# A change to a kernel

A Trainium2 kernel in raw Bass. Each change is traced through the code before it is run; then its result is given, and at the end why.

## The inputs

From the reference program:

~~~python
D_MODEL = 1024
BATCH = 1
SEQ = 256
DEPTH = 2
N_MIXERS = 2
N_RET = (DEPTH + 1) // 2
N_LRU = DEPTH // 2
RET_HEADS = D_MODEL // 256
RET_DK = 256
RET_DV = 2 * RET_DK
RET_QK_W = RET_HEADS * RET_DK
RET_V_W = RET_HEADS * RET_DV
RET_CHUNK = 128
ROPE_BASE = 10000.0
LRU_WIDTH = 1536
LRU_BLOCK = 256
LRU_BLOCKS = LRU_WIDTH // LRU_BLOCK
LRU_CONV = 4
LRU_C = 8.0
D_FF = ((8 * D_MODEL // 3 + 255) // 256) * 256
NORM_EPS = 1e-6
DEPTH_2 = 1
GRID_W = 64
CTX_LEN = 256
D_SSD = D_MODEL
SSD_HEADDIM = 64
SSD_HEADS = D_SSD // SSD_HEADDIM
SSD_GROUPS = 4
SSD_HEADS_PER_GROUP = SSD_HEADS // SSD_GROUPS
SSD_STATE = 128
CONV_W = 5
CHUNK = 128
CONV_DIM = D_SSD + 2 * SSD_GROUPS * SSD_STATE
D_FOURIER = D_MODEL // 2
FOURIER_GROUPS = 4
FOURIER_CH = D_FOURIER // FOURIER_GROUPS
D_MIX = D_SSD + D_FOURIER
D_PROJ = D_SSD + CONV_DIM + 2 * SSD_HEADS + D_FOURIER
N_EXPERT_GROUPS = 4
EXPERTS_PER_GROUP = 8
N_EXPERTS = N_EXPERT_GROUPS * EXPERTS_PER_GROUP
TOP_K_INNER = 2
def setup_inputs(seed=0):
    out = dict(first_inputs(seed))
    for name, value in second_inputs(seed + 1).items():
        if name != "x":
            out[name + "_2"] = value
    return out
def setup_inputs(seed=0):
    import zlib
    import numpy as np
    out = dict(_drawn_inputs(seed))
    spreads = {}
    factors = {'lru_gate_b': 14.461,
     'ctx_2': 4.232,
     'norm1_2': 2.885,
     'conv_b_2': 8.0,
     'd_skip_2': 200.0,
     'ssd_norm_2': 3.546,
     'b_rg_2': 21.957,
     'b_re_2': 18.345,
     'norm2_2': 3.251}
    for name, (base, spread) in spreads.items():
        noise = np.random.default_rng([zlib.crc32(name.encode()), seed]).standard_normal(out[name].shape)
        drawn = base * np.exp(spread * noise) if base else spread * noise
        out[name] = jnp.asarray(drawn.astype(out[name].dtype))
    for name, factor in factors.items():
        out[name] = (out[name] * factor).astype(out[name].dtype)
    return out
~~~

## The kernel

This version passes the check below. Parts that the changes do not touch are left out, as marked.

~~~python
from contextlib import ExitStack
import numpy as np
import concourse.bass as bass
from concourse import mybir
F32 = mybir.dt.float32
F32R = mybir.dt.float32r
I32 = mybir.dt.int32
ALU = mybir.AluOpType
ACT = mybir.ActivationFunctionType
AX_X = mybir.AxisListType.X
P = 128
T = 256
D = 1024
KD = D // P
EPS = 1e-6
HEADS, DK, DV = 4, 256, 512
KV = HEADS * DV // P
# ... lines 18 to 21 left out
FF = 2816
KF = FF // P
SH, SP_, SG_, SN = 16, 64, 4, 128
KX, KB = D // P, SG_ * SN // P
# ... lines 26 to 33 left out
UNIT = 4096
BPU = UNIT // P
BPC = 8
CHUNK = BPC * P
SPLIT = 3
# ... lines 39 to 44 stand in the diff
_VEC = [("norm_g", 8 * KD), ("lconv_w", LCONV * KL), ("lconv_b", KL), ("lgate_b", 2 * KL), ("a_param", KL),
        ("b_mod", 6 * KD), ("norm1", KD), ("conv_w", CONV * 16), ("conv_b", 16), ("d_skip", KD), ("ssd_norm", KD),
        ("norm2", KD), ("final", KD), ("c", 2 * KD), ("b_route", NG + NE), ("dt_bias", 1), ("a_log", 1),
        ("eps", 1), ("desc", NJ), ("forward", 1), ("backward", 1), ("fold", 2)]
# ... lines 49 to 53 left out
STREAM = [("ret_g", 0, 4), ("ret_v", 0, 4), ("ret_q", 0, 2), ("ret_k", 0, 2), ("mod", 0, 1), ("ret_out", 0, 4),
          ("mod", 1, 2), ("ffn_in0", 0, 11), ("ffn_out0", 0, 6), ("mod", 3, 2), ("lru_u", 0, 3), ("lru_y", 0, 3),
          ("lru_gate", 0, 1), ("mod", 5, 1), ("lru_gate", 1, 1), ("mod", 6, 2), ("lru_out", 0, 3), ("mod", 8, 2), ("ffn_in1", 0, 11),
          ("ffn_out1", 0, 6), ("mod", 10, 2), ("ssd_b", 0, 1), ("ssd_xs", 0, 2), ("ssd_c", 0, 1), ("ssd_f", 0, 1),
          ("ssd_z", 0, 2), ("mix_out", 0, 3)]
# ... lines 59 to 71 left out
CHUNK_AT, _n = {}, 0
# ... lines 73 to 77 left out
    CHUNK_AT[_name] = _n, _blocks_of // BPC
# ... lines 79 to 81 left out
CHUNK_UNIT = [(UNIT_AT["ssd_b" if _name == "ctx_b" else _name, _i * BPC // BPU + (_name == "lru_out")], _i * BPC % BPU * P) for _name, (_f, _c) in CHUNK_AT.items()
# ... lines 83 to 86 left out
TILE, _seq = {}, []
def _tiles(name, n):
    _seq.extend((name, i) for i in range(n))
_tiles("g", 8)
_tiles("v", 8)
_tiles("q", 4)
_tiles("k", 4)
def _mod(*units):
    _seq.extend(("mod", i) for i in units)
for _kind, _h in (("s", 0), ("s", 1), ("o", 0), ("s", 2), ("o", 1), ("t", 0), ("s", 3), ("o", 2), ("t", 1), ("o", 3),
                  ("mod", 0), ("t", 2), ("t", 3)):
    if _kind == "mod":
# ... lines 99 to 108 stand in the diff
for _i in range(KL):
    if _i == KL // 2:
        _mod(5)
    _seq.append(("lru_gate", _i))
_mod(6, 7)
# ... lines 114 to 120 stand in the diff
_tiles("ssd_dt", 1)
for _m in range(KX):
    _seq.append(("ssd_xs", _m))
# ... lines 124 to 127 left out
_tiles("ssd_c", KB // 2)
_tiles("ssd_f", 2)
# ... lines 130 to 146 left out
for _kind, _i in head_order():
    if _kind == "states":
        _tiles("state", SG_)
    else:
        _seq.append((_kind, _i))
_tiles("mix_out", 4)
_tiles("route", 1)
_tiles("t_tok", 4)
# ... lines 155 to 162 stand in the diff
        def sb(name, shape, dt=F32):
            x = ctx.enter_context(nc.sbuf_tensor(name, shape, dt))
            base[name] = nc.sbuf_base - 4 * int(np.prod(shape[1:]))
            return x
        def over(of, off, name, *dims):
            return nc.alloc_sbuf_tensor_at(name, [P, *dims], F32R, offset=base[of] + 4 * off)
# ... lines 169 to 173 left out
        X = sb("X", [P, KD, T])
# ... lines 175 to 189 left out
        HM = sb("HM", [P, 2 * KD, T])
        SQ = sb("SQ", [P, KD, T])
        work = sb("work", [P, 13888])
        H, M = HM[:, 0:KD, :], HM[:, KD:2 * KD, :]
# ... lines 194 to 197 left out
        def cut(v, *dims):
            if len(dims) == 1:
                return v
            if len(dims) == 2:
                return v.rearrange("p (a b) -> p a b", b=dims[1])
            return v.rearrange("p (a b c) -> p a b c", b=dims[1], c=dims[2])
        def at(off, *dims, of=None):
            return cut((work if of is None else of)[:, off:off + int(np.prod(dims))], *dims)
        def col(name, i=0, n=1, rows=P):
            return vec[0:rows, VOFF[name][0] + i:VOFF[name][0] + i + n]
        q, k, v, sg = at(0, HEADS * 2, T), at(2048, HEADS * 2, T), at(4096, 2, HEADS * DV), at(8192, KV, T)
# ... lines 209 to 212 left out
        omv = at(48, 8, 2, of=small)
        rtok = small[:, 80:82]
        osd, ors = small[:, 64:72], small[:, 72:80]
        rcos, rsin = cst[:, 0:512], cst[:, 512:1024]
        decay = at(1024, HEADS, 384, of=flat_cst)
        in_hi, in_lo = over("HM", KD * T, "in_hi", KD, T), over("SQ", 0, "in_lo", KD, T)
        hid_hi, hid_lo = over("work", 0, "hid_hi", KF, T), over("work", KF * T, "hid_lo", KF, T)
# ... lines 220 to 225 stand in the diff
            return (n - MIX0) % SPLIT if n >= MIX0 else n % SPLIT
        def part_hi(n):
            return w_hi[set_of(n)]
        def part_lo(n):
            return w_lo[set_of(n)]
# ... lines 231 to 239 left out
        go_hi, go_lo = over("work", 0, "go_hi", KL, T), over("work", 9256, "go_lo", KL, T)
        def r_tiles(i, n=1):
            return M[:, i:i + n, :] if i < KD else lr_tail[:, i - KD:i - KD + n, :]
# ... lines 243 to 293 left out
        bank_full = [sem(f"bank_full{i}") for i in range(ROT)]
        bank_read = [sem(f"bank_read{i}") for i in range(ROT)]
# ... lines 296 to 305 left out
        def bank(t):
            return ps[:, t % ROT, :]
        def down_bank(col, cols):
            return (4, 5, 0, 1)[col // cols]
        def await_room(pe, t):
            if t >= ROT:
                pe.wait_ge(bank_read[t % ROT], t // ROT)
        def await_full(eng, t):
            eng.wait_ge(bank_full[t % ROT], t // ROT + 1)
        def await_read(eng, t):
            eng.wait_ge(bank_read[t % ROT], t // ROT + 1)
        def chunks_by(name, j):
            first, count = CHUNK_AT[name]
            if name == "ret_v":
                return first + 4 * (j + 1) + 2
            if name == "ret_out" or name.startswith("ffn_out"):
                return min(first + -(-2 * (j + 1) * (KV if name == "ret_out" else KF) // BPC) + 2, CHUNK_AT["mix_out"][0])
            if name in OUTER and j < 4:
                return first + 10 + j // 2
            upto = first + 2 * (j + 1) + 2
            return min(upto, first + count) if name == "lru_y" else upto
        def await_unit(eng, u):
            if u:
                eng.wait_ge(slot_full[SLOT[u]], 16 * (TURN[u] + (SLOT[u] != 0)))
# ... lines 330 to 335 stand in the diff
        def await_norm(eng, n):
            kind, i = NORMS[n]
            if kind == "ffn":
                await_read(eng, TILE[f"ffn_in{i}", KF - 1])
# ... lines 340 to 349 left out
        def _(sp):
# ... lines 351 to 359 left out
            for u in range(1, DENSE):
                if TURN[u]:
                    sp.wait_ge(slot_used[SLOT[u]], TURN[u])
                if u == DENSE - 1:
                    await_full(sp, TILE["state", SG_ - 1])
# ... lines 365 to 380 left out
            for n in range(RING):
                if EXPERT_SLOT[n] == PART_SLOT:
                    sp.wait_ge(s["h_ready"], KD)
                    first = 0
# ... lines 385 to 408 left out
        def _(pool):
            steps = [0]
            def settle(x):
                x.then_inc(s["pool_step"], 1)
                steps[0] += 1
                pool.wait_ge(s["pool_step"], steps[0])
# ... lines 415 to 454 left out
            await_full(pool, TILE["ssd_xs", KX - 1])
            pool.dma_start(cst[:, 0:2048], a["ssd_cst"]).then_inc(s["ld_ssd"], 16)
            pool.dma_start(wr[1], a["wroute"][:, 4:8, :]).then_inc(s["ld_route"], 16)
            await_full(pool, TILE["ssd_z", 3])
            for h in range(SH):
                await_read(pool, TILE["row", h])
                if h >= 4:
                    await_full(pool, TILE["y", h // 2 - 2])
                cg = c_lat[:, h // 4:h // 4 + 1, :].to_broadcast([P, 2, T])
                pool.tensor_tensor(out=cut(ce_at[h % 4], 2, T), in0=cut(act2[:, h % 2, :], 2, T), in1=cg, op=ALU.mult).then_inc(
# ... lines 465 to 468 left out
            pool.tensor_tensor(out=SQ[:, 0, :], in0=SQ[:, 0, :], in1=SQ[:, 1, :], op=ALU.add).then_inc(s["sum_ready"], 1)
        @block.tensor
        def _(pe):
            left = []
            def weights(name, i):
                u = UNIT_AT[name, i]
                await_unit(pe, u)
                if u:
                    left.append(slot_used[SLOT[u - 1]])
                return ring[SLOT[u]]
            def mm(o, l, r, start, stop, inc=None):
                i = pe.matmul(o, l, r, start=start, stop=stop)
                if left:
                    assert inc is None
                    i.then_inc(left.pop(), 1)
                elif inc is not None:
                    i.then_inc(inc, 1)
                return i
            def gemm(name, tile, mtiles, ktiles, src, ready=None, cols=T, per=2, first_block=0, first_tile=0):
                for m in range(mtiles):
                    t = TILE[tile, first_tile + m // per]
                    if m % per == 0:
                        await_room(pe, t)
                    for c in range(ktiles):
# ... lines 493 to 497 left out
                        last = c == ktiles - 1 and (m % per == per - 1 or m == mtiles - 1)
# ... lines 499 to 503 left out
            def chunk_begin(n):
                pe.wait_ge(s["w_lo_ready"], n + 1)
                chunk_end()
                behind[0] = True
# ... lines 508 to 511 left out
            def split_gemm(name, mtiles, ktiles, hi, lo, ready=None, tile=None, first_m=0, unit=weights):
                for m in range(first_m, mtiles):
                    t = TILE[tile or name, m // 2]
                    if m % 2 == 0:
                        await_room(pe, t)
                    for c in range(ktiles):
                        b = m * ktiles + c
                        if b % BPU == 0:
                            unit(name, b // BPU)
                        n = CHUNK_AT[name][0] + b // BPC
                        if b % BPC == 0:
                            chunk_begin(n)
                        if m == 0 and ready is not None:
                            ready(c)
                        wh, wl = (w[:, b % BPC * P:(b % BPC + 1) * P] for w in (part_hi(n), part_lo(n)))
                        o = bank(t)[:, (m % 2) * T:(m % 2 + 1) * T]
                        mm(o, wh, hi[:, c, :], c == 0, False)
# ... lines 529 to 534 stand in the diff
                    if c * BPC % BPU == 0 and (i or c):
                        weights(name, c * BPC // BPU)
                    chunk_begin(n)
                    pe.wait_ge(s["in_lo_ready"], KD * i + c + 1)
                    for m in range(BPC):
                        t = TILE["g" if name == "ret_g" else name, m // 2]
                        if c == 0 and m % 2 == 0:
                            await_room(pe, t)
                        wh, wl = (w[:, m * P:(m + 1) * P] for w in (part_hi(n), part_lo(n)))
                        o = bank(t)[:, (m % 2) * T:(m % 2 + 1) * T]
                        mm(o, wh, in_hi[:, c, :], c == 0 and m % 2 == 0, False)
                        mm(o, wh, in_lo[:, c, :], False, False)
                        mm(o, wl, in_hi[:, c, :], False, c == KD - 1 and m % 2 == 1,
                           bank_full[t % ROT] if c == KD - 1 and m % 2 == 1 else None)
                    after(c)
            def mod_rows(i):
# ... lines 551 to 554 left out
                await_room(pe, t)
# ... lines 556 to 574 left out
            def output_sums(i):
                pe.wait_ge(s["osum_ready"], i + 1)
                mm(ps[:, STAT, 0:T], ones[:, :], SQ[:, 0, :], True, False)
                pe.wait_ge(s["osq_ready"], 4 * i + 4)
# ... lines 579 to 595 left out
            def turned(t, srcs, last=True):
                for n, src in enumerate(srcs):
                    i = pe.transpose(bank(t)[:, n * P:(n + 1) * P], src, ident[:, :])
                i.then_inc(bank_full[t % ROT], 1)
# ... lines 600 to 606 left out
            for h in range(HEADS):
                t = TILE["v", 2 * h]
                await_room(pe, t)
                await_room(pe, t + 1)
                for c in range(KD):
# ... lines 612 to 616 left out
                    wh, wl = (w[:, c % 2 * 512:(c % 2 + 1) * 512] for w in (part_hi(n), part_lo(n)))
# ... lines 618 to 624 left out
            def scores(h):
                t = TILE[f"s{h}", 0]
                await_room(pe, t)
# ... lines 628 to 633 left out
            def values(h):
# ... lines 635 to 637 left out
                await_room(pe, t0)
                mm(bank(t0), sT[:, h % 2, 0:P], v[:, 0, h * DV:(h + 1) * DV], True, True, bank_full[t0 % ROT])
                await_room(pe, t1)
                mm(bank(t1), sT[:, h % 2, P:T], v[:, 0, h * DV:(h + 1) * DV], True, False)
                mm(bank(t1), sT[:, h % 2, T:T + P], v[:, 1, h * DV:(h + 1) * DV], False, True, bank_full[t1 % ROT])
            def turn_head(h):
                for tau in range(2):
                    t = TILE[f"t{h}", tau]
                    await_room(pe, t)
                    await_read(pe, TILE[f"o{h}", tau])
                    turned(t, [on[:, (2 * h + tau) % 4, c * P:(c + 1) * P] for c in range(4)])
            pe.wait_ge(s["ld_glob"], 48)
            for step, h in ((scores, 0), (scores, 1), (values, 0), (scores, 2), (values, 1), (turn_head, 0), (scores, 3),
# ... lines 651 to 657 stand in the diff
                if layer:
# ... lines 659 to 666 stand in the diff
            split_gemm("lru_y", KL, KD, in_hi, in_lo)
            chunk_end()
            for n in range(KL // 2):
                if n % 3 == 0:
                    w = weights("lru_gate", n // 3)
                pe.wait_ge(s["uc_ready"], 2 * n + 2)
                for gate in range(2):
                    t = TILE["lru_gate", 2 * n + gate]
                    await_room(pe, t)
                    for m in range(2):
                        for c in range(2):
                            b = ((n % 3) * 2 + gate) * 4 + m * 2 + c
                            mm(bank(t)[:, m * T:(m + 1) * T], w[:, b * P:(b + 1) * P], uc[:, 2 * n + c, :], c == 0,
                               c == 1, bank_full[t % ROT] if m == 1 and c == 1 else None)
# ... lines 681 to 687 left out
            for m in range(0, KD, 2):
                await_room(pe, TILE["lru_out", m // 2])
            for n in range(3):
# ... lines 691 to 695 left out
                for b in range(4 * KD):
# ... lines 697 to 705 left out
                    wh, wl = (x[:, b % BPC * P:(b % BPC + 1) * P] for x in (part_hi(ch), part_lo(ch)))
                    last = n == 2 and c == 3 and m % 2 == 1
# ... lines 708 to 736 left out
            def both(m):
                t, n = TILE["ssd_xs", m], CHUNK_AT["ssd_xs"][0] + m
                await_room(pe, t)
# ... lines 740 to 744 left out
                if m == 0:
                    for c in range(KD):
                        wh, wl = (w[:, c * P:(c + 1) * P] for w in (part_hi(n), part_lo(n)))
# ... lines 748 to 750 left out
                    for c in range(KD):
                        pe.wait_ge(s["in_lo_ready"], KD * 4 + c + 1)
                        wh, wl = (w[:, c * P:(c + 1) * P] for w in (part_hi(n), part_lo(n)))
# ... lines 754 to 758 left out
                for c in range(KD):
                    wh, wl = (w[:, c * P:(c + 1) * P] for w in (part_hi(n), part_lo(n)))
# ... lines 761 to 766 left out
            def turn(m):
                pe.wait_ge(s["wt_ready"], KB // 2 + m + 1)
                t = TILE["turn", m]
                await_room(pe, t)
                x = xs_both(m)
                turned(t, [x[:, n, tau * P:(tau + 1) * P] for n in range(2) for tau in range(2)])
            def turn_b(j):
                pe.wait_ge(s["wt_ready"], j + 1)
                t = TILE["turn_b", j]
                await_room(pe, t)
                turned(t, [b_ctx[:, 2 * j + n, tau * P:(tau + 1) * P] for tau in range(2) for n in range(2)])
            await_room(pe, TILE["ssd_dt", 0])
# ... lines 779 to 794 left out
            def dft_in(g):
                t = TILE["dft", 3 * g]
                await_room(pe, t)
# ... lines 798 to 802 left out
            def dft_tokens(g):
                t = TILE["dft", 3 * g + 1]
                await_room(pe, t)
# ... lines 806 to 810 left out
            def dft_out(g):
                t = TILE["dft", 3 * g + 2]
                await_room(pe, t)
# ... lines 814 to 825 left out
            await_room(pe, t)
# ... lines 827 to 830 left out
            i.then_inc(bank_full[t % ROT], 1)
# ... lines 832 to 838 left out
            await_room(pe, t)
# ... lines 840 to 851 left out
            def carried_states():
# ... lines 853 to 856 left out
                for g in range(SG_):
                    t = TILE["state", g]
                    await_room(pe, t)
# ... lines 860 to 870 left out
            for kind, i in head_order():
# ... lines 872 to 875 left out
                elif kind == "cb":
                    t = TILE["cb", i]
                    await_room(pe, t)
# ... lines 879 to 881 left out
                elif kind == "row":
                    t = TILE["row", i]
                    await_room(pe, t)
# ... lines 885 to 890 left out
                else:
                    t = TILE["y", i]
                    await_room(pe, t)
# ... lines 894 to 915 left out
            def logits(j):
                t = TILE["route", 0]
                await_read(pe, TILE["mix_out", j])
                for tau in range(2):
                    for c in (2 * j, 2 * j + 1):
                        last = tau == 1 and c == KD - 1
                        mm(bank(t)[:, tau * 64:tau * 64 + NG + NE], X[:, c, tau * P:(tau + 1) * P], wr[c // 4][:, c % 4, :],
                           tau == 0 and c == 0, last, bank_full[t % ROT] if last else None)
            for j in range(4):
                await_room(pe, TILE["mix_out", j])
            await_room(pe, TILE["route", 0])
            n_outer = KD * (FG + 2)
            for b in range(KD * (KX + FG)):
                c, m = ((KX + b // KD) % (KX + FG), b % KD) if b < n_outer else (2 + (b - n_outer) % 6, (b - n_outer) // 6)
                t = TILE["mix_out", m // 2]
                if b == 0:
                    await_unit(pe, UNIT_AT["mix_out", 0])
# ... lines 933 to 939 left out
                wh, wl = (w[:, b % BPC * P:(b % BPC + 1) * P] for w in (part_hi(n), part_lo(n)))
# ... lines 941 to 946 left out
                last = c == KX - 1 and m % 2 == 1
# ... lines 948 to 962 left out
            for half in range(2):
                for tau in range(2):
                    tt = TILE["t_tok", 2 * half + tau]
                    await_room(pe, tt)
                    turned(tt, [X[:, 4 * half + c, tau * P:(tau + 1) * P] for c in range(4)])
            t = TILE["route", 1]
            await_room(pe, t)
# ... lines 970 to 997 left out
            await_read(pe, TILE["route", 0])
            await_read(pe, TILE["route", 1])
# ... lines 1000 to 1008 left out
            with pe.Fori(0, n_rounds) as r:
                def four_pairs(b, begin, end=False):
                    turns = r * (EXPERT_UNITS // BODY) + b
                    for n in range(4):
                        pair, tp, par = turns * 4 + n, n // 2, n % 2
                        first, second = begin and n == 0, begin and n == 1
# ... lines 1015 to 1093 left out
        def _(act):
            steps = [0]
            def fn(o, i, f, inc=None, **kw):
                x = act.activation(o, i, f, **kw)
                if inc is not None:
                    x.then_inc(inc, 1)
                return x
            def settle(x):
                x.then_inc(s["act_step"], 1)
                steps[0] += 1
                act.wait_ge(s["act_step"], steps[0])
            def read(t, o, f=ACT.Copy, cols=512, **kw):
                await_full(act, t)
                fn(o, bank(t)[:, 0:cols], f, bank_read[t % ROT], **kw)
            def pairs(v, j):
                return v[:, 2 * j:2 * j + 2, :].rearrange("p a b -> p (a b)")
            def squares(src, ready):
                for j in range(4):
                    ready(j)
                    fn(pairs(SQ, j), pairs(src, j), ACT.Square, s["sq_ready"])
            def load_norm_tables():
                act.preload_act_table_set(NORM_TABLES)
            def inv_rms(n, bk=STAT, loaded=False):
                if not loaded:
                    load_norm_tables()
                act.wait_ge(s["stats_full"], n + 1)
                if n:
                    await_norm(act, n - 1)
# ... lines 1122 to 1128 stand in the diff
                if i:
                    inv_rms(2 * i - 1, loaded=True)
                    mixer_last(OUTPUTS[i - 1])
                for j in range(4):
# ... lines 1133 to 1140 left out
                    fn(pairs(sq2, j), pairs(X, j), ACT.Square, s["sq_ready"])
                    if i:
                        weights_hi(first + j + 3)
                for u in units:
                    mod_read(u)
                weights_hi(first + KD)
                inv_rms(2 * i, loaded=i > 0)
            def mod_read(i):
                if i >= 2:
                    act.wait_ge(s["mod_full"], i - 1)
# ... lines 1151 to 1161 stand in the diff
                        fn(pairs(M, j), bank(t), ACT.Copy, bank_read[t % ROT])
            def x_after(i):
                return lambda j: act.wait_ge(s["x_ready"], KD * i + 2 * j + 2)
            chunk = [0]
            def weights_hi(upto):
                for n in range(chunk[0], upto):
# ... lines 1168 to 1174 left out
                    if n == MIX0:
                        await_full(act, TILE["ssd_z", 3])
                    if n == MIX0 + 2:
                        await_full(act, TILE["y", KX - 1])
# ... lines 1179 to 1232 left out
            def ffn(layer):
                for j in range(KF // 2):
# ... lines 1235 to 1240 left out
                    await_read(act, TILE[f"ffn_in{layer}", 2 * j])
# ... lines 1242 to 1250 left out
            for j in range(KL // 2):
                t = TILE["lru_u", j]
                weights_hi(chunks_by("lru_u", j))
                await_full(act, t)
# ... lines 1255 to 1269 left out
            def gate_tiles(n):
                for gate in range(2):
                    t = TILE["lru_gate", 2 * n + gate]
                    await_full(act, t)
# ... lines 1274 to 1330 left out
            def center(t, dsts, kinds):
                await_full(act, t)
# ... lines 1333 to 1335 left out
            def center_both(m):
                t = TILE["ssd_xs", m]
                await_full(act, t)
# ... lines 1339 to 1345 left out
            def turned_b(j):
                t = TILE["turn_b", j]
                await_full(act, t)
                fn(b_tok[:, :, 2 * j * P:(2 * j + 2) * P], cut(bank(t), 2, 2 * P), ACT.Copy, bank_read[t % ROT])
            def turned_tile(m):
                t = TILE["turn", m]
                await_full(act, t)
# ... lines 1353 to 1427 left out
            def dft_out(g):
                t = TILE["dft", 3 * g + 2]
                await_full(act, t)
                if g == 0:
                    await_full(act, TILE["ssd_z", 1])
# ... lines 1433 to 1455 left out
            for h in range(SH):
# ... lines 1457 to 1461 left out
                await_full(act, t)
                if h >= 4:
                    await_full(act, TILE["y", h // 2 - 2])
# ... lines 1465 to 1492 left out
            for j in range(4):
                weights_hi(min(CHUNKS, MIX0 + 10 + j))
                await_read(act, TILE["mix_out", j])
# ... lines 1496 to 1498 left out
            def token_rows(j):
                t = TILE["t_tok", j]
                await_full(act, t)
# ... lines 1502 to 1547 left out
        def _(dve):
            steps = [0]
            def settle(x):
                x.then_inc(s["dve_step"], 1)
                steps[0] += 1
                dve.wait_ge(s["dve_step"], steps[0])
            def tt(o, x, y, op, inc=None):
                i = dve.tensor_tensor(out=o, in0=x, in1=y, op=op)
                if inc is not None:
                    i.then_inc(inc, 1)
                return i
# ... lines 1559 to 1568 left out
            MUL, ADD, SUB, MAX, EQ = ALU.mult, ALU.add, ALU.subtract, ALU.max, ALU.is_equal
# ... lines 1570 to 1582 left out
            def weights_lo(upto):
                for n in range(chunk[0], upto):
                    u, lo = CHUNK_UNIT[n]
                    dve.wait_ge(s["w_hi_ready"], n + 1)
                    tt(part_lo(n)[:, :], ring[SLOT[u]][:, lo:lo + CHUNK], part_hi(n)[:, :].bitcast(F32), SUB,
                       s["w_lo_ready"])
                chunk[0] = max(chunk[0], upto)
# ... lines 1590 to 1597 left out
            def output_squares(i, lo):
                for j in (1, 2):
                    lo(j)
# ... lines 1601 to 1606 stand in the diff
            def residual_of(i, c):
                stt(X[:, c, :], M[:, c, :], gain_of(2 * i + 1)(c), X[:, c, :], MUL, ADD, s["x_ready"])
            def residual(i, j):
# ... lines 1610 to 1614 left out
            def next_input(i, name):
                first = CHUNK_AT[name][0]
                dve.wait_ge(s["rstd_ready"], 2 * i)
                settle(tt(M[:, 0, :], M[:, 0, :], rstd[:, :], MUL))
                residual_of(i - 1, 0)
                settle(tt(M[:, 1, :], M[:, 1, :], rstd[:, :], MUL))
                remainder(i, 0)
                residual_of(i - 1, 1)
                for j in range(4):
# ... lines 1624 to 1630 stand in the diff
                        remainder(i, 2 * j)
                    remainder(i, 2 * j + 1)
                    if j:
                        weights_lo(first + (0, 3, 5, 6)[j])
                for j in range(1, 4):
                    dve.wait_ge(s["sq_ready"], 4 * i + j + 1)
                    settle(tt(sq2[:, 0:2, :], sq2[:, 0:2, :], sq2[:, 2 * j:2 * j + 2, :], ADD))
                tt(sq2[:, 0, :], sq2[:, 0, :], sq2[:, 1, :], ADD, s["sum_ready"])
                weights_lo(first + KD)
# ... lines 1640 to 1653 left out
            for j in range(8):
# ... lines 1655 to 1657 left out
                await_full(dve, t)
# ... lines 1659 to 1677 left out
            for kind, dst in (("q", q), ("k", k)):
                for h in range(HEADS):
                    t = TILE[kind, h]
                    weights_lo(chunks_by(f"ret_{kind}", h))
                    await_full(dve, t)
# ... lines 1683 to 1689 left out
            def decayed(h):
                t = TILE[f"s{h}", 0]
                await_full(dve, t)
                tt(sT[:, h % 2, :], bank(t)[:, 0:384], decay[:, h, :], MUL, bank_read[t % ROT])
            def head_norm(h):
                for tau in range(2):
                    j, t = 2 * h + tau, TILE[f"o{h}", tau]
                    await_full(dve, t)
                    settle(dve.bn_stats(ost[:, j, :], bank(t)))
                    dve.bn_aggr(omv[:, j, :], ost[:, j, :]).then_inc(s["omv_ready"], 1)
                for tau in range(2):
# ... lines 1701 to 1703 left out
                    ts(on[:, j % 4, :], bank(t), omv[:, j, 0:1], SUB, ors[:, j:j + 1], MUL, bank_read[t % ROT])
            def gated(h):
                for tau in range(2):
                    t = TILE[f"t{h}", tau]
                    await_full(dve, t)
# ... lines 1709 to 1711 left out
                    tt(g4, g4, cut(bank(t), 4, P), MUL, bank_read[t % ROT])
            def gate_lo(h):
                for tau in range(2):
                    t = TILE[f"t{h}", tau]
                    dve.wait_ge(s["gate_hi"], 2 * h + tau + 1)
                    hi, lo = (x[:, 4 * h:4 * h + 4, tau * P:(tau + 1) * P] for x in (sg_hi, sg_lo))
                    tt(lo, sg[:, 4 * h:4 * h + 4, tau * P:(tau + 1) * P], hi.bitcast(F32), SUB, s["gate_lo"])
            for step, h in ((decayed, 0), (decayed, 1), (head_norm, 0), (decayed, 2), (head_norm, 1), (gated, 0),
# ... lines 1720 to 1727 stand in the diff
                return tt(mod[:, lo:hi, :], ps[:, MODB, 2 * lo:2 * hi].rearrange("p (a b) -> p a b", b=2), bm, ADD)
            def modulation():
                settle(modulated(0, 5 * KD))
                for n, (part, which, gain) in enumerate(((4, 0, "norm2"), (1, 0, "norm1"), (1, 1, "norm1"))):
                    stt(coef[:, 2 - n, :], mod[:, part * KD:(part + 1) * KD, which], 1.0, col(gain, 0, KD), ADD, MUL,
                        s["coef_ready"] if n == 2 else None)
            def ffn(layer):
                for j in range(KF // 2):
                    tg, tu = TILE[f"ffn_in{layer}", 2 * j], TILE[f"ffn_in{layer}", 2 * j + 1]
                    hid, hi = cut(act2[:, j % 2, :], 2, T), hid_hi[:, 2 * j:2 * j + 2, :]
                    weights_lo(chunks_by(f"ffn_in{layer}", 2 * j))
                    if layer and j == 2:
                        modulation()
                    if layer and j == 5:
                        dve.wait_ge(s["ctx_dev"], 1)
                        dve.reciprocal(lnb, lnb).then_inc(s["ctx_rstd"], 1)
                    if j == 0:
                        dve.wait_ge(s["mod_full"], 3 if layer == 0 else 10)
                        dve.wait_ge(s["rstd_ready"], 4 * layer + 3)
                    await_full(dve, tg)
                    tt(hid, cut(bank(tg), 2, T), rstd2, MUL, bank_read[tg % ROT])
                    weights_lo(chunks_by(f"ffn_in{layer}", 2 * j + 1))
                    await_full(dve, tu)
                    tt(scaled_up, cut(bank(tu), 2, T), rstd2, MUL, bank_read[tu % ROT])
                    await_read(dve, tu)
                    dve.wait_ge(s["silu_ready"], KF // 2 * layer + j + 1)
# ... lines 1754 to 1761 stand in the diff
            first, count = CHUNK_AT["lru_u"][0], CHUNK_AT["lru_u"][1] + CHUNK_AT["lru_y"][1]
            for i in range(KL):
                weights_lo(first + min(count, 10 + (5 * i + 4) // 4))
                dve.wait_ge(s["tap_ready"], i + 1)
                wk = [col("lconv_w", kk * KL + i) for kk in range(LCONV)]
                for kk in range(1, LCONV):
                    x = stt(uc[:, i, :], upad[:, i, kk:kk + T], wk[kk], uc[:, i, :], MUL, ADD,
# ... lines 1769 to 1773 left out
            def arguments(k):
                await_read(dve, TILE["lru_gate", 4 * k + 1])
                await_read(dve, TILE["lru_gate", 4 * k + 3])
                settle(stt(four(li, k), four(li, k), 1.0, four(uc, k), ADD, MUL))
# ... lines 1778 to 1812 left out
            def taps(t, dsts, srcs, kinds, step=None):
                order = [kk for kk in range(CONV) if kk != CPAD]
                for kk in order if step is None else order[step:step + 1]:
                    d = kk - CPAD
                    lo, hi = max(0, -d), T - max(0, d)
                    for n, (o, x, m) in enumerate(zip(dsts, srcs, kinds)):
                        o2 = o[..., lo:hi]
                        last = kk == order[-1] and n == len(dsts) - 1
                        i = stt(o2, x[..., lo + d:hi + d], col("conv_w", kk * 16 + m), o2, MUL, ADD,
                                bank_read[t % ROT] if last else None)
# ... lines 1823 to 1825 left out
            def taps_both(m):
# ... lines 1827 to 1829 left out
                taps(t, [xs_both(m)], [cut(bank(t), 2, T)], [m])
            def taps_two(name, v, j, first, step=None):
                if not step:
                    centers[0] += 2
                    dve.wait_ge(s["center_ready"], centers[0])
                t = TILE[name, j]
                taps(t, [v[:, 2 * j + n, :] for n in range(2)], [bank(t)[:, n * T:(n + 1) * T] for n in range(2)],
# ... lines 1837 to 1843 stand in the diff
                    weights_lo(s0 + 3)
            weights_lo(s0 + 4)
            dve.wait_ge(s["wdt_hi_ready"], 1)
            tt(wdt_lo[:, :, :], wdt[:, :, :], wdt_hi[:, :, :].bitcast(F32), SUB, s["wdt_lo_ready"])
# ... lines 1848 to 1850 left out
            normed(8, lambda c: X[:, c, :], lambda c: SQ[:, c, :])
            for c in range(KD):
# ... lines 1853 to 1855 left out
                tt(in_lo[:, c, :], SQ[:, c, :], in_hi[:, c, :].bitcast(F32), SUB, s["in_lo_ready"])
# ... lines 1857 to 1861 left out
            for m in range(KX):
                taps_both(m)
                weights_lo(s0 + 8 + m)
                if m == 1:
                    await_full(dve, t_dt)
# ... lines 1867 to 1910 left out
            await_full(dve, t)
            dve.tensor_copy(tok6[:, :, :].rearrange("p a b -> p (a b)"), bank(t)[:, 0:6 * ND]).then_inc(bank_read[t % ROT], 1)
# ... lines 1913 to 1921 left out
            await_full(dve, t)
# ... lines 1923 to 1937 left out
            def y_out(pair):
                t = TILE["y", pair]
                await_full(dve, t)
# ... lines 1941 to 1947 left out
            def masked(g):
                t = TILE["cb", g]
                await_full(dve, t)
# ... lines 1951 to 1957 left out
            def clamped(h):
                t = TILE["row", h]
                await_full(dve, t)
                if h >= 4:
                    await_full(dve, TILE["y", h // 2 - 2])
# ... lines 1963 to 1968 left out
            await_full(dve, TILE["ssd_z", 3])
# ... lines 1970 to 1999 left out
            for j in range(4):
                t = TILE["mix_out", j]
                weights_lo(min(CHUNKS, MIX0 + 10 + j))
                await_full(dve, t)
# ... lines 2004 to 2008 left out
            await_full(dve, t)
# ... lines 2010 to 2062 left out
            await_full(dve, t)
# ... lines 2064 to 2122 left out
            with dve.Fori(0, n_rounds) as r:
                def four_pairs(b, begin=False, end=False):
                    turns = r * (EXPERT_UNITS // BODY) + b
                    for n in range(4):
# ... lines 2127 to 2136 left out
                        dve.tensor_reduce(gcol[:, par, :], weighted, AX_X, ADD).then_inc(s["gcol_ready"], 1)
                        ts(SGt[:, par, :], weighted, 0.0, ALU.is_gt, inc=s["sc_free"])
                        last = end and n == 3
# ... lines 2140 to 2177 left out
def _outer_blocks(w, tiles=None):
# ... lines 2179 to 2182 left out
    first = x[:, :BPC].transpose(0, 2, 1, 3)
# ... lines 2184 to 2227 left out
    one = {n: np.asarray(x) for n, x in i.items()}
# ... lines 2229 to 2253 left out
    for layer in range(2):
# ... lines 2255 to 2305 left out
~~~

## The check

Each version is built for the chip and then run in the instruction-level simulator with its race detector on. The run must end, and the outputs must be finite and agree with the reference within bounds. A version can fail by a data race, a semaphore race, a deadlock, NaN or inf, wrong values, a read of memory that it has not written, or a refusal by the build. The simulator fills memory that was never written with NaN and refuses most reads of bytes that still belong to an earlier tile.

## Change 1, to the kernel above

~~~diff
--- before.py
+++ after.py
@@ -39,6 +39,7 @@
 RING = 6
 ROT = 6
 STAT, MODB = 6, 7
+WIDE = 6
 STRIP = 32
 MODS = 12
 NORM_TABLES = "natural_log_exp_and_others"
@@ -99,10 +100,10 @@
         _mod(_h)
     else:
         _tiles(f"{_kind}{_h}", 1 if _kind == "s" else 2)
-_tiles("ret_out", 4)
+_tiles("ret_out", WIDE + 1)
 _mod(1, 2)
 _tiles("ffn_in0", 2 * KF // 2)
-_tiles("ffn_out0", 4)
+_tiles("ffn_out0", WIDE + 1)
 _mod(3, 4)
 _tiles("lru_u", KL // 2)
 _tiles("lru_y", KL // 2)
@@ -114,7 +115,7 @@
 _tiles("lru_out", 4)
 _mod(8, 9)
 _tiles("ffn_in1", 2 * KF // 2)
-_tiles("ffn_out1", 4)
+_tiles("ffn_out1", WIDE + 1)
 _mod(10, 11)
 TURN_LAG = 2
 _tiles("ctx_b", KB // 2)
@@ -155,8 +156,7 @@
 _seq.append(("route", 1))
 for _n, _item in enumerate(_seq):
     TILE[_item] = _n
-GATHER0 = [TILE["route", 1] % ROT, ROT - TILE["route", 1] % ROT]
-assert GATHER0 in ([2, 4], [4, 2])
+GATHER0 = {4: [4, 2], 2: [2, 4], 1: [1, 3], 0: [0, 2]}[TILE["route", 1] % ROT]
 def two_blocks(nc, a, out):
     ctx = ExitStack()
     with ctx:
@@ -220,6 +220,8 @@
         w_at = [("ring5", 0), ("ring5", 2 * CHUNK), ("HM", 0)]
         w_hi = [over(of, off, f"w_hi{n}", CHUNK) for n, (of, off) in enumerate(w_at)]
         w_lo = [over(of, off + CHUNK, f"w_lo{n}", CHUNK) for n, (of, off) in enumerate(w_at)]
+        hid_both = over("work", 0, "hid_both", 2, KF, T)
+        sg_both = over("work", 0, "sg_both", 3, KV, T)
         sg_hi, sg_lo = over("work", 0, "sg_hi", KV, T), over("work", 8192, "sg_lo", KV, T)
         MIX0 = CHUNK_AT["mix_out"][0]
         def set_of(n):
@@ -330,6 +332,8 @@
             else:
                 for j in range(4):
                     eng.wait_ge(first_in[j], 16)
+        def last_tile(name):
+            return 3 if name == "lru_out" else WIDE
         OUTPUTS = ("ret_out", "ffn_out0", "lru_out", "ffn_out1")
         NORMS = [("ret", 0), ("x", 0), ("ffn", 0), ("x", 1), ("lru", 0), ("x", 2), ("ffn", 1), ("x", 3), ("v", 0), ("h", 0),
                  ("h", 1)]
@@ -529,6 +533,31 @@
                         mm(o, wh, lo[:, c, :], False, False)
                         mm(o, wl, hi[:, c, :], False, c == ktiles - 1,
                            bank_full[t % ROT] if c == ktiles - 1 and m % 2 == 1 else None)
+            def wide_gemm(name, ktiles, both, ready):
+                for m in range(KD):
+                    t = TILE[name, min(m, WIDE)]
+                    if m <= WIDE:
+                        await_room(pe, t)
+                    for c in range(ktiles):
+                        b = m * ktiles + c
+                        if b % BPU == 0:
+                            weights(name, b // BPU)
+                        n = CHUNK_AT[name][0] + b // BPC
+                        if b % BPC == 0:
+                            chunk_begin(n)
+                        if m == 0:
+                            ready(c)
+                        wh, wl = (w[:, b % BPC * P:(b % BPC + 1) * P] for w in (part_hi(n), part_lo(n)))
+                        x = both[:, :, c, :]
+                        last = c == ktiles - 1
+                        if m < WIDE:
+                            mm(cut(bank(t), 2, T), wh, x, c == 0, False)
+                            mm(bank(t)[:, 0:T], wl, x[:, 0, :], False, last, bank_full[t % ROT] if last else None)
+                            continue
+                        o = bank(t)[:, m % 2 * T:(m % 2 + 1) * T]
+                        mm(o, wh, x[:, 0, :], c == 0, False)
+                        mm(o, wh, x[:, 1, :], False, False)
+                        mm(o, wl, x[:, 0, :], False, last, bank_full[t % ROT] if last and m % 2 else None)
             def outer_gemm(name, i, after):
                 for c in range(KD):
                     n = CHUNK_AT[name][0] + c
@@ -651,7 +680,7 @@
                             (values, 2), (turn_head, 1), (values, 3), (mod_rows, 0), (turn_head, 2), (mod_cols, 0),
                             (turn_head, 3)):
                 step(h)
-            split_gemm("ret_out", KD, KV, sg_hi, sg_lo, lambda c: pe.wait_ge(s["gate_lo"], 2 * (c // 4 + 1)))
+            wide_gemm("ret_out", KV, sg_both[:, 0:3:2], lambda c: pe.wait_ge(s["gate_lo"], 2 * (c // 4 + 1)))
             next_input(1, "ffn_in0", (1, 2))
             def ffn(layer):
                 split_gemm(f"ffn_in{layer}", 14, KD, in_hi, in_lo, first_m=BPC)
@@ -659,8 +688,8 @@
                     pe.wait_ge(s["ctx_sum"], 1)
                     mm(ps[:, STAT, T:2 * T], ones[:, :], sqc[:, 0, :], True, True, s["ctx_full"])
                 split_gemm(f"ffn_in{layer}", 2 * KF, KD, in_hi, in_lo, first_m=14)
-                split_gemm(f"ffn_out{layer}", KD, KF, hid_hi, hid_lo,
-                           lambda c: pe.wait_ge(s["hid_ready"], KF // 2 * layer + c // 2 + 1))
+                wide_gemm(f"ffn_out{layer}", KF, hid_both,
+                          lambda c: pe.wait_ge(s["hid_ready"], KF // 2 * layer + c // 2 + 1))
             ffn(0)
             next_input(2, "lru_u", (3, 4))
             split_gemm("lru_u", KL, KD, in_hi, in_lo, first_m=BPC)
@@ -1122,7 +1151,7 @@
                 settle(fn(lnb[:, :], ps[:, bk, 0:T], ACT.Ln, scale=1.0 / D, bias=col("eps")))
                 fn(rstd[:, :], lnb[:, :], ACT.Exp, s["rstd_ready"], scale=-0.5)
             def mixer_last(name):
-                t = TILE[name, 3]
+                t = TILE[name, last_tile(name)]
                 fn(pairs(M, 3), bank(t), ACT.Copy, bank_read[t % ROT])
             def next_input(i, name, units):
                 first = CHUNK_AT[name][0]
@@ -1151,11 +1180,16 @@
                 read(TILE["mod", i], act2[:, i % 2, :])
             def mixer_out(name, before=None):
                 for j in range(4):
-                    t = TILE[name, j]
+                    t = TILE[name, j if j < 3 else last_tile(name)]
                     if before is not None:
                         before(j)
                     if j == 3:
                         load_norm_tables()
+                    if name != "lru_out" and j < 3:
+                        await_read(act, TILE[name, 2 * j])
+                        await_read(act, TILE[name, 2 * j + 1])
+                        fn(pairs(SQ, j), pairs(M, j), ACT.Square, s["osq_ready"])
+                        continue
                     await_full(act, t)
                     fn(pairs(SQ, j), bank(t), ACT.Square, s["osq_ready"])
                     if j < 3:
@@ -1601,6 +1635,21 @@
                     dve.wait_ge(s["osq_ready"], 4 * i + j + 1)
                     settle(tt(SQ[:, 0:2, :], SQ[:, 0:2, :], SQ[:, 2 * j:2 * j + 2, :], ADD))
                 tt(SQ[:, 0, :], SQ[:, 0, :], SQ[:, 1, :], ADD, s["osum_ready"])
+            def wide_outputs(i, ktiles):
+                name = OUTPUTS[i]
+                first = CHUNK_AT[name][0]
+                for m in range(WIDE):
+                    t = TILE[name, m]
+                    weights_lo(min(first + -(-(m + 1) * ktiles // BPC) + 2, CHUNK_AT["mix_out"][0]))
+                    await_full(dve, t)
+                    tt(M[:, m, :], bank(t)[:, 0:T], bank(t)[:, T:2 * T], ADD, bank_read[t % ROT])
+                    if m == WIDE - 2:
+                        dve.wait_ge(s["osq_ready"], 4 * i + 2)
+                        settle(tt(SQ[:, 0:2, :], SQ[:, 0:2, :], SQ[:, 2:4, :], ADD))
+                weights_lo(chunks_by(name, 3))
+                dve.wait_ge(s["osq_ready"], 4 * i + 3)
+                settle(tt(SQ[:, 0:2, :], SQ[:, 0:2, :], SQ[:, 4:6, :], ADD))
+                tt(SQ[:, 0, :], SQ[:, 0, :], SQ[:, 1, :], ADD, s["osum_ready"])
             def scaled_output(j):
                 m2 = M[:, 2 * j:2 * j + 2, :]
                 settle(tt(m2, m2, rstd2, MUL))
@@ -1624,7 +1673,7 @@
                     if j:
                         residual(i - 1, j)
                     if j == 2:
-                        await_read(dve, TILE[OUTPUTS[i - 1], 3])
+                        await_read(dve, TILE[OUTPUTS[i - 1], last_tile(OUTPUTS[i - 1])])
                     if j < 3:
                         scaled_output(j + 1)
                     if j:
@@ -1720,8 +1769,7 @@
                             (decayed, 3), (head_norm, 2), (gate_lo, 0), (gated, 1), (head_norm, 3), (gate_lo, 1), (gated, 2),
                             (gate_lo, 2), (gated, 3), (gate_lo, 3)):
                 step(h)
-            output_squares(0, lambda j: weights_lo(chunks_by("ret_out", j)))
-            weights_lo(chunks_by("ret_out", 3))
+            wide_outputs(0, KV)
             next_input(1, "ffn_in0")
             def modulated(lo, hi):
                 bm = col("b_mod", lo, hi - lo).unsqueeze(2).to_broadcast([P, hi - lo, 2])
@@ -1754,8 +1802,7 @@
                     settle(tt(hid, hid, scaled_up, MUL))
                     settle(dve.tensor_copy(hi, hid))
                     tt(hid_lo[:, 2 * j:2 * j + 2, :], hid, hi.bitcast(F32), SUB, s["hid_ready"])
-                output_squares(1 + 2 * layer, lambda j: weights_lo(chunks_by(f"ffn_out{layer}", j)))
-                weights_lo(chunks_by(f"ffn_out{layer}", 3))
+                wide_outputs(1 + 2 * layer, KF)
             ffn(0)
             next_input(2, "lru_u")
             dve.memset(upad[:, :, 0:LPAD], 0.0).then_inc(s["pads_zero"], 1)
@@ -1837,7 +1884,7 @@
                      [first + 2 * j + n for n in range(2)], step)
             for j in range(4):
                 if j == 3:
-                    await_read(dve, TILE[OUTPUTS[3], 3])
+                    await_read(dve, TILE[OUTPUTS[3], last_tile(OUTPUTS[3])])
                 scaled_output(j)
                 residual(3, j)
                 if j == 2:
~~~

### Trace

1. Hunks in order.
- `WIDE = 6`.
- `_tiles` gives ret_out, ffn_out0 and ffn_out1 seven PSUM tiles each instead of four.
- `GATHER0` becomes a dictionary keyed by `TILE["route", 1] % ROT`.
- `hid_both` and `sg_both` alias `work`.
- `last_tile` is added.
- `wide_gemm` on PE writes banks and increments `bank_full`; it replaces three `split_gemm` calls.
- ACT `mixer_last` and `mixer_out` read tile 6, and square M for j < 3.
- DVE `wide_outputs` reads banks, writes M, increments `bank_read` and sums SQ; it replaces `output_squares` at three calls.
- Two DVE waits move to `last_tile`.

2. Do the aliases name the right bytes? `hid_both` is [2, 22, 256]. Index 1 starts at 22*256 = KF*T, which is where `hid_lo` starts. `sg_both` is [3, 16, 256]. Index 2 starts at 8192, where `sg_lo` starts, and `0:3:2` picks 0 and 2. The ends are 11264 and 12288, below 13888. The writers are the `hi`/`hid_lo` and gate hi/lo writes, behind `hid_ready` and `gate_lo`, which `ready(c)` waits on at m = 0. The bytes match.

3. PE arithmetic. For m < 6, `mm(cut(bank(t), 2, T), wh, x, c == 0, False)` writes 512 fp32 columns, exactly one bank. Then `wl` adds into columns 0 to 255. With start at c = 0 only, the bits are cleared once. The left half holds wh·hi + wl·hi and the right half wh·lo, so the right product needs both halves. For m = 6, 7 the shared tile uses halves 0 and 1. The start of m = 7 clears bits of the bank, but m = 6 is complete and its data stays.

4. Could `assert inc is None` fire, now that only one matmul precedes the one that increments? Boundaries at c = ktiles-1 would need 16m+15 or 22m+21 divisible by 8. Both are odd, so a new unit or chunk never starts there. At a boundary two matmuls follow without an increment. The body of `chunk_end` is not printed.

5. Bank turnover, with b the base tile of ret_out. m = 6 uses b+6, whose `await_room` needs b read, which DVE does at m = 0. Mod tiles b+7 and b+8 need b+1 and b+2. The next four tiles, b+9 to b+12, need b+3 to b+6, the last read by `mixer_last`. Each tile gets one `bank_read`: DVE for 0 to 5, ACT `mixer_last` for 6. The ACT square of tile 6 has no `bank_read` increment, so the counts agree.

6. Can the three queues lock up? For ret_out (16 chunks), DVE at m calls `weights_lo(first + 2(m+1) + 2)`: 4 at m = 0, 10 at m = 3, 14 at m = 5. PE needs 2(m+1). ACT asks for first+6, +10, +14, +18 if its unprinted `before` uses `chunks_by`. At j = 1 ACT waits for reads of tiles 2 and 3; DVE m = 3 needs chunk 9 high, converted just before that wait. DVE at m = 4 then waits `osq_ready` 4i+2, raised by j = 1, which needs nothing later than m = 3. The last `weights_lo` reaches +18, and chunk 17 would reuse the set of chunk 14, which belongs to m = 7; tile b was read long before. For ffn (22 chunks) DVE asks 5, 8, 11, 13, 16, 19 against ACT's 8, 13, 19, 24. No cycle appears in the printed lines.

7. M and SQ ordering. M shares bytes with `in_hi`. DVE writes M[:, m] after `await_full`, and the Trainium skill's TensorE page says matmuls complete in program order, so earlier reads of `in_hi` are over. ACT squares M pair j only after `await_read` of both tiles, whose increments sit on the DVE writes. SQ sums wait 4i+2 and 4i+3, and the PE wait for 4i+4 covers pair 3. `await_read(..., last_tile(...))` covers the late copy of pair 3. These orders hold.

8. `GATHER0`. The tile total grows by 9, so the residue moves by 3: an old 4 becomes 1, which is in the dictionary; an old 2 becomes 5, which is not. The list lines 124 to 127 and 130 to 146 are not printed, so the residue cannot be counted, nor can the use of `[1, 3]` be checked. It stays open and carries no verdict.

9. Legality of the new DVE operand: `tt(M[:, m, :], bank(t)[:, 0:T], bank(t)[:, T:2 * T], ADD, bank_read[t % ROT])`. `tt` is `dve.tensor_tensor(out=o, in0=x, in1=y, op=op)`, and `bank(t)` is `ps[:, t % ROT, :]`. Both tensor inputs are therefore PSUM. Is that allowed? The Trainium skill's PSUM page says a VectorE instruction may take at most one tensor input from PSUM, and that on a second one the chip reads zeros with no error; pointer scalars are exempt, but neither operand here is one, each being [128, 256]. The other printed PSUM reads by `tt` pair the bank with SBUF: `decay`, `rstd2`, `g4`, `bm`.

10. Consequence. The instruction is emitted 6 times in each of three calls, on every schedule, starting with ret_out m = 0. If a builder check enforces the rule, the kernel is refused before anything runs. If nothing refuses it and the second input reads as zero, wh·lo is lost for output blocks 0 to 5 and the values lose the precision that the hi/lo split provides. The skill does not say what the builder or simulator does with this operand pair.

11. Weighing. Aliases, accumulation, bank counts, waits and chunk order close on printed lines. The one certain breach is the two-PSUM `tensor_tensor`, static and visible at build. A refusal is met first; wrong values come second, and a pass remains if the simulator simply adds both. The forecast is a refusal by the build.

Verdict before the run: the build refuses it (chance of passing: 27 in 100).

### Result

The version was refused by the build.

~~~text
AssertionError: tensor_tensor: in0 and in1 cannot both be in PSUM; an instruction reads at most one non-scalar input from PSUM (copy one to SBUF first)
  line 1581, in two_blocks: @block.vector
  line 1772, in _: wide_outputs(0, KV)
  line 1645, in wide_outputs: tt(M[:, m, :], bank(t)[:, 0:T], bank(t)[:, T:2 * T], ADD, bank_read[t % ROT])
  line 1589, in tt: i = dve.tensor_tensor(out=o, in0=x, in1=y, op=op)
~~~

## Trying a fix

Step 9 found it: the message names in0 and in1 of the `tt` in `wide_outputs`, both halves of `bank(t)`, first met at `wide_outputs(0, KV)`. A repair can stage one half in SBUF; `M[:, m, :]` is free there. No other printed call pairs two banks.

~~~diff
--- before.py
+++ after.py
@@ -1643,5 +1643,6 @@
                     weights_lo(min(first + -(-(m + 1) * ktiles // BPC) + 2, CHUNK_AT["mix_out"][0]))
                     await_full(dve, t)
-                    tt(M[:, m, :], bank(t)[:, 0:T], bank(t)[:, T:2 * T], ADD, bank_read[t % ROT])
+                    settle(dve.tensor_copy(M[:, m, :], bank(t)[:, T:2 * T]))
+                    tt(M[:, m, :], bank(t)[:, 0:T], M[:, m, :], ADD, bank_read[t % ROT])
                     if m == WIDE - 2:
                         dve.wait_ge(s["osq_ready"], 4 * i + 2)
~~~

The copy and the add each take one PSUM input. `settle` orders the copy before the add, and `bank_read` stays on the add, so its count is unchanged and ACT squares only the finished sum. No space is added. The module-level `GATHER0` lookup evidently succeeded, since the build reached the vector block. Left open are its use and unprinted readers of M or the banks, which could hide a race; a pass is likelier than not. Chance of passing: 69 in 100.

The patched version read memory that it had not written, or went out of bounds.

~~~text
RuntimeError: Attempt to read data for sbuf tensor sg_both_60 (id: 42) accessed memory that's potentially conflicting with
  - sg_hi_61 (line 168, 
~~~

### A second try, on top of the first

The run shows that the first fault is gone: the version builds, and a fault that the refusal hid now appears. The message, cut after "(line 168", says that a read through `sg_both` (id 42) meets bytes conflicting with `sg_hi`. Line 168 is likely the allocation in `over`. Change 1 allocates `sg_both` beside the separate tensors `sg_hi` and `sg_lo`. `gate_lo` writes through `sg_lo`, and ACT likely writes `sg_hi`; `wide_gemm` reads `sg_both[:, 0:3:2]`. Trace step 2 matched the addresses, but the simulator tracks which tensor owns the bytes. A repair must give writes and reads one tensor. Making the halves views of it keeps every offset and the wide read. `hid_both` repeats the slip: DVE writes `hid_hi` and `hid_lo`, PE reads `hid_both`, so both are mended.

~~~diff
--- before.py
+++ after.py
@@ -217,11 +217,11 @@
         decay = at(1024, HEADS, 384, of=flat_cst)
         in_hi, in_lo = over("HM", KD * T, "in_hi", KD, T), over("SQ", 0, "in_lo", KD, T)
-        hid_hi, hid_lo = over("work", 0, "hid_hi", KF, T), over("work", KF * T, "hid_lo", KF, T)
+        hid_both = over("work", 0, "hid_both", 2, KF, T)
+        hid_hi, hid_lo = hid_both[:, 0, :, :], hid_both[:, 1, :, :]
         w_at = [("ring5", 0), ("ring5", 2 * CHUNK), ("HM", 0)]
         w_hi = [over(of, off, f"w_hi{n}", CHUNK) for n, (of, off) in enumerate(w_at)]
         w_lo = [over(of, off + CHUNK, f"w_lo{n}", CHUNK) for n, (of, off) in enumerate(w_at)]
-        hid_both = over("work", 0, "hid_both", 2, KF, T)
         sg_both = over("work", 0, "sg_both", 3, KV, T)
-        sg_hi, sg_lo = over("work", 0, "sg_hi", KV, T), over("work", 8192, "sg_lo", KV, T)
+        sg_hi, sg_lo = sg_both[:, 0, :, :], sg_both[:, 2, :, :]
         MIX0 = CHUNK_AT["mix_out"][0]
         def set_of(n):
~~~

Every write of the halves now goes through the tensor that `wide_gemm` reads, at the same addresses. The middle third of `sg_both` holds `v`, but `0:3:2` skips it; the kernel already interleaves `sg` and `sg_lo` in strided slices, which suggests that ownership is kept by byte. Risks are an unprinted use that needs a tensor rather than a view, and later faults still hidden, such as from the shifted banks. A pass is somewhat likelier than not. Chance of passing: 66 in 100.

The patched version passed the check.

The run confirms both repairs together: one PSUM input per instruction, and halves written and read through one tensor. The first repair cures the PSUM fault; neither version was run on a chip. It keeps the wide matmuls and costs one more instruction per sum: a copy and a `settle` now precede each add. The second repair leaves all addresses in the printed lines as they were and changes only the tensor through which the bytes are named. It quiets the simulator's check of ownership and does not change what the printed instructions compute. The `hid_both` hunk was not tested alone. ACT's writes to `sg_hi` remain a guess at left-out lines.

## Why change 1 failed

The deciding rule is that a VectorE instruction may take at most one tensor input from PSUM. The Trainium skill's PSUM page states it, and the assertion enforces it while the instruction is being built, before any data exists. The same line would have been built 6 times in each of three calls, 18 in all. Before the change `output_squares` added only SBUF tiles, since the left and right products were summed inside PSUM by the matmuls themselves.

The second fault falls under a rule of the simulator, as far as its cut message and the passing views show: it refuses most reads, through one placed tensor, of bytes written through another that lies on the same addresses. Equal addresses do not satisfy it. Before the change `split_gemm` was given `sg_hi` and `sg_lo`, or `hid_hi` and `hid_lo`, the tensors through which the halves were written, so names and bytes agreed. Views of one tensor keep that agreement and still allow the two-part operand.

On a chip. The build refuses this version, so no program exists and nothing reaches a chip.

The trace in hindsight. Step 9 decided the refusal, and its reading of both inputs holds. Recounted: 6 × 3 = 18 instructions; 2 × 22 × 256 = 11264; 9 extra tiles move the residue by 3. Step 10's doubt about a builder check is settled by the assertion. Step 2's addresses hold, but step 11 closed the aliases on addresses alone and missed the second fault, which is one of ownership. Step 8's doubt is settled too: the `GATHER0` lookup stands before `two_blocks`, and the error arose inside that function, so the residue was 1, not 5; `[1, 3]` then passed in the patched version. Step 4 rested on the left-out `chunk_end` and step 6 on ACT's `before` argument; the patched version keeps those orders and ran to its end.

To carry over. When a change gives a VectorE instruction two tensor inputs, follow both through the helpers to their memory: at most one non-scalar input may be in PSUM, even if both lie in the same bank. When a change lays a new tensor over existing ones, check for the simulator which tensor the bytes are written through, not the addresses alone.
